# A change to a kernel

A Trainium2 kernel in raw Bass. Each change is traced through the code before it is run; then its result is given, and at the end why.

## The inputs

From the reference program:

~~~python
D_MODEL = 1024
BATCH = 1
SEQ = 512
DEPTH = 1
CHUNK = 64
N_MEM = 256
EPS = 1e-6
ROPE_THETA = 10000.0
NEG = -1e30
A_HEADS = 4
A_DK = 64
A_DV = 2 * A_DK
A_QK_W = A_HEADS * 2 * A_DK
A_WIDTH = A_HEADS * A_DV
Q_BLOCK = 128
B_HEADS = 8
B_DH = 64
B_WIDTH = B_HEADS * B_DH
B_LEFT_CHUNKS = 8
B_MAX_REL = 256
X_HEADS = 4
X_DH = D_MODEL // X_HEADS
D_FF = -(-(8 * D_MODEL) // (3 * 256)) * 256
OFF_QA = 0
OFF_KA = OFF_QA + A_QK_W
OFF_VA = OFF_KA + A_QK_W
OFF_QB = OFF_VA + A_WIDTH
OFF_KB = OFF_QB + B_WIDTH
OFF_VB = OFF_KB + B_WIDTH
OFF_GA = OFF_VB + B_WIDTH
OFF_GB = OFF_GA + D_MODEL
IN_COLS = OFF_GB + D_MODEL
GRID_W = 64
CTX_LEN = 256
D_HYENA = 512
D_GLA = D_MODEL - D_HYENA
GLA_HEADS = 4
GLA_DK = D_GLA // 2
GLA_DV = D_GLA
GLA_HEAD_DK = GLA_DK // GLA_HEADS
GLA_HEAD_DV = GLA_DV // GLA_HEADS
GATE_RANK = 16
GATE_NORMALIZER = 16.0
GLA_CHUNK = 64
SHORT_CONV = 3
FILTER_EMB = 33
FILTER_BANDS = (FILTER_EMB - 1) // 2
FILTER_HIDDEN = 64
FAST_DECAY_PCT = 0.3
def setup_inputs(seed=0):
    out = dict(first_inputs(seed))
    for name, value in second_inputs(seed + 1).items():
        if name != "x":
            out[name + "_2"] = value
    return out
def setup_inputs(seed=0):
    import zlib
    import numpy as np
    out = dict(_drawn_inputs(seed))
    spreads = {}
    factors = {'lam_k1': 3.595,
     'lam_q2': 3.807,
     'rel_bias': 8.0,
     'norm_cross_g': 8.0,
     'norm_mem_g': 6.595,
     'ctx_2': 3.68,
     'c_ctx_2': 4.791,
     'conv_b_2': 3.777,
     'gk_b_fwd_2': 8.0,
     'gk_w_bwd_2': 3.787,
     'gk_b_bwd_2': 8.0,
     'gla_norm_2': 8.0,
     'norm_ffn_g': 5.65,
     'norm_mlp_2': 3.799}
    for name, (base, spread) in spreads.items():
        noise = np.random.default_rng([zlib.crc32(name.encode()), seed]).standard_normal(out[name].shape)
        drawn = base * np.exp(spread * noise) if base else spread * noise
        out[name] = __import__('jax').numpy.asarray(drawn.astype(out[name].dtype))
    for name, factor in factors.items():
        out[name] = (out[name] * factor).astype(out[name].dtype)
    return out
~~~

## The kernel

This version passes the check below. Parts that the changes do not touch are left out, as marked.

~~~python
from contextlib import ExitStack
import concourse.bass as bass
import numpy as np
from concourse import mybir
ALU = mybir.AluOpType
ACT = mybir.ActivationFunctionType
AX = mybir.AxisListType
F32 = mybir.dt.float32
F32R = mybir.dt.float32r
P = 128
D = 1024
DT = D // P
S = 512
ST = S // P
MEM = 256
EPS = 1e-6
# ... lines 17 to 19 left out
A_HEADS, A_DK = 4, 64
B_HEADS, B_DH = 8, 64
X_HEADS = 4
# ... lines 23 to 26 left out
MAX_REL = 256
REL = 2 * MAX_REL + 1
# ... lines 29 to 40 left out
SLOTS = 3
SLAB_KT = 8
VEC_ROWS = [("norm_mix_g", 8), ("norm_cross_g", 8), ("norm_mem_g", 8), ("norm_ffn_g", 8),
# ... lines 44 to 47 left out
VEC_AT, _at = {}, 0
for _name, _n in VEC_ROWS:
    VEC_AT[_name] = _at
    _at += _n
VECS = _at
VEC_SPLIT = VEC_AT["b_ada_2"]
class Stage:
    def __init__(self, name, n, kt, source, unroll=3):
        self.name, self.n, self.kt, self.source, self.unroll, self.base = name, n, kt, source, unroll, 0
class Pos:
    def __init__(self, stage, it, j, lo):
        self.it, self.j, self.lo = it, j, lo
        self.pair = it * (stage.unroll // 2) + (lo + j) // 2
        self.i = it * stage.unroll + (lo + j)
        b = stage.base + lo + j
        self.slot = b % SLOTS
        self.turn = it * (stage.unroll // SLOTS) + b // SLOTS
        self.u = self.i + stage.base
def each_unit(eng, stage, body, lo=0, hi=None):
    hi = stage.n if hi is None else hi
    k = stage.unroll
    start = lo
    if stage.base + lo < SLOTS:
        for j in range(k):
            body(Pos(stage, 0, j, lo))
        start = lo + k
    n = (hi - start) // k
    if n >= 2:
        with eng.Fori(0, n, 1) as it:
            for j in range(k):
                body(Pos(stage, it, j, start))
        start += n * k
    for j in range(hi - start):
        body(Pos(stage, j // k, j % k, start))
class Own:
    def __init__(self, eng, sem):
        self.eng, self.sem, self.n, self.at = eng, sem, 0, 0
# ... lines 85 to 89 left out
    def step(self, ins):
        self.mark(ins)
        self.settle()
# ... lines 93 to 96 left out
def build(nc, t, out):
    ctx = ExitStack()
    with ctx:
        top = [16512]
        def place(name, shape, dt=F32, at=None):
# ... lines 102 to 107 left out
        def sem(name):
            return ctx.enter_context(nc.semaphore(name))
# ... lines 110 to 114 left out
        hH = place("hH", [P, DT, S], F32R)
        hL = place("hL", [P, DT, S], F32R)
        r_at = top[0]
        r = place("r", [P, S])
        acc = place("acc", [P, S])
        tmp = [place(f"tmp{i}", [P, S]) for i in range(4)]
        ident = place("ident", [P, P])
        ones = place("ones", [P, P])
        swap = place("swap", [P, P])
        anti = place("anti", [P, P])
        vec = place("vec", [P, VECS])
# ... lines 126 to 129 left out
        lam_parts = place("lam_parts", [P, 4, A_DK])
# ... lines 131 to 136 left out
        def z(name, kb, shape, dt=F32):
            return place(name, shape, dt, at=Z + int(kb * 1024))
        def hz(name, kb, shape, dt=F32):
            return place(name, shape, dt, at=h_at + int(kb * 1024))
        qA = z("qA", 0, [P, 4, S])
        kA = z("kA", 8, [P, 4, S])
        qB = z("qB", 16, [P, 4, S])
# ... lines 144 to 148 left out
        rope = z("rope", 64, [P, 2, S])
        vecload = z("vecload", 68, [P, 2, P])
        bias_t = z("bias_t", 80, [P, B_HEADS, S])
# ... lines 152 to 154 left out
        rel_ext = z("rel_ext", 16, [B_HEADS, 768])
# ... lines 156 to 166 left out
        rm = z("rm", 88, [P, MEM])
        kc = z("kc", 48, [P, DT, MEM])
        vc = z("vc", 56, [P, 2, D])
        qc = z("qc", 64, [P, DT, S])
        oH = z("oH", 0, [P, DT, S], F32R)
        oL = z("oL", 16, [P, DT, S], F32R)
# ... lines 173 to 176 left out
        ctxtok = z("ctxtok", 88, [P, 2, D])
        ctxT = z("ctxT", 96, [P, DT, MEM])
        rc = z("rc", 88, [P, MEM])
# ... lines 180 to 237 left out
        ps = ctx.enter_context(nc.psum_tensor("ps", [P, 8, S], F32))
        def bank(i, n=S, m=P):
            return ps[0:m, i, 0:n]
# ... lines 241 to 294 left out
        for s_ in stages:
            s_.base = total
            total += s_.n
        st = {s_.name: s_ for s_ in stages}
# ... lines 299 to 303 left out
        unit_done = sem("unit_done")
        bank_free = sem("bank_free")
        res = {n: sem("res_" + n) for n in
               ("rope", "up", "out", "co", "gu", "dn2", "wo", "m1", "m2_3")}
        tok_in, const_in, vec_in, lam_in, rope_in, rel_in = (
            sem(n) for n in ("tok_in", "const_in", "vec_in", "lam_in", "rope_in", "rel_in"))
        vec_t, vec_ok, x_t, x_sq, x_c, x_acc, stat_sum, stat_v, stat_r = (
            sem(n) for n in ("vec_t", "vec_ok", "x_t", "x_sq", "x_c", "x_acc", "stat_sum",
                             "stat_v", "stat_r"))
        silu_c, rel_ok, rel_out, rel_back, rel_mm, bias_ok = (
            sem(n) for n in ("silu_c", "rel_ok", "rel_out", "rel_back", "rel_mm", "bias_ok"))
        rot_done, roped, v_turned, v_kept, sig_done = (
            sem(n) for n in ("rot_done", "roped", "v_turned", "v_kept", "sig_done"))
        cond_ok, mod_in, mod_mm, lam_exp, lam_ok = (
            sem(n) for n in ("cond_ok", "mod_in", "mod_mm", "lam_exp", "lam_ok"))
        row_out = [sem(f"row_out{i}") for i in range(4)]
        scored, maxed, exped, normed, turned, kept, pv_done, pv_out = (
            {k: sem(f"{k}_{n}") for k in "abc"} for n in
            ("scored", "maxed", "exped", "normed", "turned", "kept", "pv_done", "pv_out"))
        head_sq, head_mm, head_v, head_r = (sem(n) for n in ("head_sq", "head_mm", "head_v", "head_r"))
# ... lines 324 to 330 stand in the diff
        kend_mm, kend_kept, state_mm, state_ok, fb_mm, att_ok, o_mm, o_sq = (
            sem(n) for n in ("kend_mm", "kend_kept", "state_mm", "state_ok", "fb_mm", "att_ok", "o_mm", "o_sq"))
        gh_mm, gh_v, gh_r, gh_y = (sem("gla_head_" + n) for n in ("mm", "v", "r", "y"))
        f_mm, f_arg, f_sin, f_out = (sem("filt_" + n) for n in ("mm", "arg", "sin", "out"))
        ab_done, ab_sq, ab_h, ab_l, nrm_mm, nrm_v, nrm_r = (
            sem(n) for n in ("ab_done", "ab_sq", "ab_h", "ab_l", "nrm_mm", "nrm_v", "nrm_r"))
        w_ok, wt_mm, wt_h, wt_l, y_t, y_h, y_l, yt_mm, y2_ok = (
            sem(n) for n in ("w_ok", "wt_mm", "wt_h", "wt_l", "y_t", "y_h", "y_l", "yt_mm", "y2_ok"))
        fin_h, fin_t, fin_c, fin_out = (sem(n) for n in ("fin_h", "fin_t", "fin_c", "fin_out"))
        STATS = ["x", "mem", "cross", "ctx", "ffn", "fin1", "mix2", "mlp2", "fin2"]
        stat_no = {n: i for i, n in enumerate(STATS)}
        def wide(a):
            return a[:].rearrange("p (a b) c -> p a (b c)", a=2)
        def vcol(name, i=0):
            c = VEC_AT[name]
            if isinstance(i, int):
                return vec[:, c + i:c + i + 1]
            return vec[:, c:c + 8][:, bass.ds(i, 1)]
        ATT = {"a": (A_HEADS * ST, 2, 3), "b": (B_HEADS * ST, 3, 4), "c": (X_HEADS * ST, 3, 4)}
        def keys_of(kind, qt):
            return 2 if kind == "c" else qt + 1
        block = ctx.enter_context(nc.Block())
        CONSTS_IN = 16 * 2 + 5
        @block.sync
        def _(sp):
            sp.dma_start(ident[:], t["k_square"][0]).then_inc(tok_in, 16)
# ... lines 357 to 362 stand in the diff
                        sp.wait_ge(low_done, pos.u - (SLOTS - 1))
                    dst = wide(raw[pos.slot]) if stage.name == "ada" else raw[pos.slot][:, 0:stage.kt, 0:width(stage)]
                    sp.dma_start(dst, stage.source(pos)).then_inc(slab_in[pos.slot], 16)
                each_unit(sp, stage, load, lo, hi)
            for name in ("rope", "va", "qkb", "vb", "gate"):
                stream(st[name])
            sp.wait_ge(const_in, CONSTS_IN)
            for d, name in enumerate(("gk_w_fwd_2", "gk_w_bwd_2")):
                sp.dma_start(gate_w[d * RANK:(d + 1) * RANK, d, :], t[name][0]).then_inc(gate_in, 16)
            stream(st["ada"])
            stream(st["up"], 0, 3)
            sp.wait_ge(pv_out["b"], B_HEADS // 2)
# ... lines 375 to 407 left out
        def _(pool):
# ... lines 409 to 416 left out
            pool.dma_start(hankel[:], bass.AP(bias_dram, MAX_REL - P + 1, [[1, P], [768, B_HEADS], [1, S]])).then_inc(rel_back, 16)
            def low(stage):
                n = width(stage)
                def one(pos):
                    pool.wait_ge(high_done, pos.u + 1)
                    pool.tensor_tensor(WL[pos.slot][:, 0:stage.kt, 0:n], raw[pos.slot][:, 0:stage.kt, 0:n],
                                       WH[pos.slot][:, 0:stage.kt, 0:n].bitcast(F32),
                                       ALU.subtract).then_inc(low_done, 1)
                each_unit(pool, stage, one)
            for stage in stages:
                low(stage)
# ... lines 428 to 444 stand in the diff
                    act.wait_ge(result or unit_done, value)
                n = width(s_)
                act.activation(WH[slot][:, 0:s_.kt, 0:n], raw[slot][:, 0:s_.kt, 0:n],
                               ACT.Copy).then_inc(high_done, 1)
            def follow(stage, after=None, result=None, lo=0):
                def inner(pos):
                    high(stage, pos.slot, pos.turn + 1, result, pos.u + 1)
                    if after:
                        after(pos)
                inside = max(lo, stage.n - SLOTS)
                if inside > lo and stage.n > SLOTS:
                    each_unit(act, stage, inner, lo, inside)
                for i in range(max(inside, lo), stage.n):
                    pos = Pos(stage, i // stage.unroll, i % stage.unroll, 0)
                    high_at(stage.base + i + SLOTS, result)
                    if after:
                        after(pos)
            def high_at(u, result=None):
                if u < len(all_units):
                    high(all_units[u][0], u % SLOTS, u // SLOTS, result, u - SLOTS + 1)
            def prep_tile(n, n0, k, dst, squares):
                act.wait_ge(x_t, n0 + k + 1)
                if k >= 2:
                    act.wait_ge(x_acc, n0 + k - 1)
                act.activation(dst, bank(3 + k % 2, n), ACT.Copy).then_inc(x_c, 1)
                act.wait_ge(x_c, n0 + k + 1)
                act.activation(squares[k % 2][:, 0:n], dst, ACT.Square).then_inc(x_sq, 1)
            def prep(tiles, n0, keep):
                for k in range(DT):
                    prep_tile(tiles * P, n0, k, keep[:, k, :], tmp[2:4])
            def stat(name, dst, n=S):
                act.wait_ge(stat_v, stat_no[name] + 1)
                act.activation(dst[:, 0:n], tmp[3][:, 0:n], ACT.Sqrt).then_inc(stat_r, 1)
            def finish(stat_name):
                stat(stat_name, r)
                for k in range(DT):
                    act.wait_ge(fin_t, k + 1)
                    act.activation(final[:, :, k * P:(k + 1) * P],
                                   bank(3 + k % 2).rearrange("p (t c) -> p t c", c=P), ACT.Copy).then_inc(fin_c, 1)
# ... lines 484 to 498 stand in the diff
                    act.wait_ge(v_turned, n0 + i + 1)
                    act.activation(dst[:, 0:tt, i * P:(i + 1) * P],
                                   bank(5 + (n0 + i) % 2, tt * P).rearrange("p (t c) -> p t c", c=P),
                                   ACT.Copy).then_inc(v_kept, 1)
                return one
            def values(stage, dst, n0, tt=ST):
# ... lines 505 to 525 left out
            def attend(kind):
                items, lag, ahead = ATT[kind]
                comps = 2 if kind == "a" else 1
                for s_ in range(items + lag):
                    if s_ < items:
# ... lines 531 to 533 left out
                        for c in range(comps):
                            j = 2 * (n % 2) + c
                            if kind == "a":
                                src, dst = bank(3 + j, nk), pA[n % 2][:, c, 0:nk]
                                if n >= 2:
                                    act.wait_ge(turned["a"], n - 1)
                                scale = A_DK ** -0.5
                            elif kind == "b":
                                src, dst, scale = pB[n % 4][:, 0:nk], pB[n % 4][:, 0:nk], 1.0
                            else:
                                src, dst, scale = bank(3 + n % 4, nk), pC[n % 4][:, 0:nk], 1.0 / 16
# ... lines 545 to 553 left out
                    if m >= 0:
                        h, qt = m // ST, m % ST
                        kn = keys_of(kind, qt)
                        act.wait_ge(turned[kind], m + 1)
                        if h >= 2:
                            act.wait_ge(pv_done[kind], h - 1)
                        dst = (pcT if kind == "c" else attT)[h % 2]
# ... lines 561 to 588 stand in the diff
                if (pos.lo + pos.j) % 2 == 0:
                    act.wait_ge(bank_free, pos.u + 1)
                    act.activation(tmp[pos.slot][:], tmp[pos.slot][:], ACT.Silu).then_inc(silu_done, 1)
            follow(st["gu"], silu)
            for name in ("dn0", "dn1", "dn2"):
                follow(st[name])
            act.wait_ge(stat_v, stat_no["fin1"] + 1)
            act.activation(r[:], tmp[2][:], ACT.Sqrt).then_inc(stat_r, 1)
# ... lines 597 to 701 left out
        def _(pe):
            def prep_tile(src, tiles, n0, k):
                if k >= 2:
                    pe.wait_ge(x_c, n0 + k - 1)
                for i in range(tiles):
                    ins = pe.transpose(ps[:, 3 + k % 2, i * P:(i + 1) * P], src[:, i, k * P:(k + 1) * P], ident[:])
                ins.then_inc(x_t, 1)
            def prep(src, tiles, n0):
                for k in range(DT):
                    prep_tile(src, tiles, n0, k)
            def stat(name, ready, value, n=S):
                pe.wait_ge(ready, value)
                pe.matmul(bank(7, n), ones[:], acc[:, 0:n], start=True, stop=True).then_inc(stat_sum, 1)
            def unit(pos, stage, rh, rl, n=S, m=P, extra=None):
                pe.wait_ge(low_done, pos.u + 1)
                if not isinstance(pos.u, int) or pos.u >= SLOTS:
                    pe.wait_ge(bank_free, pos.u - (SLOTS - 1))
                for dst, rh_, rl_, n_ in [(bank(pos.slot, n, m), rh, rl, n)] + ([extra(pos)] if extra else []):
                    k = 0
                    for w, a in ((WH, rh_), (WH, rl_), (WL, rh_)):
                        for q in range(stage.kt):
                            ins = pe.matmul(dst, w[pos.slot][:, q, 0:m], a[:, q, :], start=(k == 0),
                                            stop=(k == 3 * stage.kt - 1))
                            k += 1
                ins.then_inc(unit_done, 1)
            def opening(name, rh, rl, order, ready, group):
                stage = st[name]
                first = [Pos(stage, 0, j, 0) for j in range(group)]
                pe.wait_ge(low_done, stage.base + group)
                if stage.base:
                    pe.wait_ge(bank_free, stage.base - SLOTS + group)
                for c, (value, q) in enumerate(order):
                    if value:
                        pe.wait_ge(ready, value)
                    for pos in first:
                        for e, (w, a) in enumerate(((WH, rh), (WH, rl), (WL, rh))):
                            ins = pe.matmul(bank(pos.slot), w[pos.slot][:, q, :], a[:, q, :],
                                            start=(c == 0 and e == 0), stop=(c == stage.kt - 1 and e == 2))
                        if c == stage.kt - 1:
                            ins.then_inc(unit_done, 1)
            def after_opening(name, rh, rl, order, ready, group=1):
                opening(name, rh, rl, order, ready, group)
                units(name, rh, rl, S, group)
            def tiles(n0=0, n=DT):
                return [(n0 + k + 1, k) for k in range(n)]
            def units(name, rh, rl, n=S, lo=0, hi=None):
                stage = st[name]
                each_unit(pe, stage, lambda pos: unit(pos, stage, rh, rl, n), lo, hi)
            def finish(stat_name):
                for k in range(DT):
# ... lines 752 to 754 left out
                    for i in range(ST):
                        ins = pe.transpose(ps[:, 3 + k % 2, i * P:(i + 1) * P], tmp[k % 2][:, i * P:(i + 1) * P], ident[:])
                    ins.then_inc(fin_t, 1)
            pe.wait_ge(tok_in, 32)
# ... lines 759 to 770 stand in the diff
                for b in range(ST):
                    d = ST - 1 - b
                    ins = pe.matmul(ps[:, 5 + h % 2, b * P:(b + 1) * P], hankel[:, h, d * P:(d + 1) * P],
                                    anti[:], start=(b == 0), stop=True, skip_group_check=True)
                ins.then_inc(rel_mm, 1)
            stage = st["rope"]
            for i in range(stage.n + 1):
                if i == 0:
                    opening("rope", hH, hL, tiles(), h_ok, 2)
# ... lines 780 to 805 left out
            def ada(i):
                u = st["ada"].base + i
                pe.wait_ge(low_done, u + 1)
                if i % 4 == 0 and i:
                    pe.wait_ge(bank_free, u)
                for q in range(2):
                    for w in (WH, WL):
                        k = 2 * (i % 4) + q
                        ins = pe.matmul(bank(1, S, 4), cR[:, k, :], wide(w[u % SLOTS])[:, q, :],
                                        start=(k == 0 and w is WH), stop=(k == DT - 1 and w is WL))
# ... lines 816 to 822 stand in the diff
                        q = slice(qt * P, (qt + 1) * P)
                        if kind == "a":
                            if n >= 2:
# ... lines 826 to 832 left out
                        elif kind == "b":
# ... lines 834 to 836 left out
                            ins = pe.matmul(bank(3 + n % 4, nk), qB[rows, h // 2, q], kB[rows, h // 2, 0:nk],
                                            start=True, stop=True)
                        else:
                            if n >= 4:
                                pe.wait_ge(exped["c"], n - 3)
                            for j in range(2):
# ... lines 843 to 849 stand in the diff
                        pe.wait_ge(normed[kind], m + 1)
                        if m >= 2:
                            pe.wait_ge(kept[kind], m - 1)
                        src = {"a": lambda c: pA[m % 2][:, 0, c], "b": lambda c: pB[m % 4][:, c],
                               "c": lambda c: pC[m % 4][:, c]}[kind]
# ... lines 855 to 861 stand in the diff
                            if h >= 1:
                                pe.wait_ge(pv_out["c"], 2 * h)
                            for j in range(2):
# ... lines 865 to 867 left out
                        else:
                            if kind == "a":
                                if h >= 1:
                                    pe.wait_ge(pv_out["a"], h)
                                v, c, rows = vA, slice(h * P, (h + 1) * P), slice(0, P)
                            else:
                                if h >= 2 and h % 2 == 0:
                                    pe.wait_ge(pv_out["b"], h // 2)
                                v, c, rows = vB, slice(h * B_DH, (h + 1) * B_DH), slice(64 * (h % 2), 64 * (h % 2) + 64)
                            for b in range(ST):
# ... lines 878 to 883 stand in the diff
            pe.wait_ge(bias_ok, B_HEADS + 1)
            pe.wait_ge(cond_ok, 1)
# ... lines 886 to 899 stand in the diff
            pe.wait_ge(mod_in, 16)
            for c in range(4):
                ins = pe.transpose(ps[:, 5, c * 48:(c + 1) * 48], mod_rows[:, c, :], ident[0:48, 0:48])
            ins.then_inc(mod_mm, 1)
            opening("out", mgH, mgL, tiles(), res["up"], 1)
            pe.wait_ge(x_acc, 2 * DT)
            pe.matmul(bank(6, MEM), ones[:], mem_acc[:], start=True, stop=True).then_inc(stat_sum, 1)
            units("out", mgH, mgL, S, 1)
            units("mk", memH, memL, MEM, 0, 3)
# ... lines 909 to 921 stand in the diff
            units("gu", hH, hL, S, 1)
            pe.wait_ge(res["gu"], 15)
            units("dn0", fH[:, 0:8], fL[:, 0:8])
            units("dn1", fH[:, 8:15], fL[:, 8:15])
            pe.wait_ge(res["gu"], FT)
            units("dn2", fH[:, 15:22], fL[:, 15:22])
            stat("fin1", res["dn2"], DT)
            pe.matmul(bank(6), ones[:], acc2[:], start=True, stop=True).then_inc(stat_sum, 1)
# ... lines 930 to 1048 left out
            for c in range(HT):
                for tt in range(HT):
                    for j in range(2):
                        src = (tmp[tt][:] if j == 0 else decay[:, tt, :])[:, c * P:(c + 1) * P]
# ... lines 1053 to 1084 left out
        def _(dve):
# ... lines 1086 to 1088 left out
            def stat(name, n=S, at=7):
                dve.wait_ge(stat_sum, stat_no[name] + 1)
                own.step(dve.tensor_scalar(tmp[3][:, 0:n], bank(at, n), 1.0 / D, EPS, ALU.mult, ALU.add))
                dve.reciprocal(tmp[3][:, 0:n], tmp[3][:, 0:n]).then_inc(stat_v, 1)
            def split(src, dh, dl):
                own.step(dve.tensor_scalar(dh, src, 1.0, None, ALU.mult))
                return dve.tensor_tensor(dl, src, dh.bitcast(F32), ALU.subtract)
            def prep(tiles, n0):
                n = tiles * P
                own.step(dve.memset(acc[:], 0.0))
                for k in range(DT):
                    dve.wait_ge(x_sq, n0 + k + 1)
                    dve.tensor_tensor(acc[:, 0:n], acc[:, 0:n], tmp[2 + k % 2][:, 0:n], ALU.add).then_inc(x_acc, 1)
                    dve.wait_ge(x_acc, n0 + k + 1)
            def finish(stat_name, g):
                stat(stat_name)
                dve.wait_ge(stat_r, stat_no[stat_name] + 1)
                for k in range(DT):
                    if k >= 2:
                        dve.wait_ge(fin_t, k - 1)
                    dve.scalar_tensor_tensor(tmp[k % 2][:], x[:, k, :], vcol(g, k), r[:], ALU.mult, ALU.mult).then_inc(fin_h, 1)
            dve.wait_ge(rel_in, 16)
            dve.tensor_copy(rel_ext[:, REL:768], rel_ext[:, REL - 1:REL].to_broadcast([B_HEADS, 768 - REL])).then_inc(rel_ok, 1)
# ... lines 1112 to 1119 stand in the diff
                if k >= 2:
                    dve.wait_ge(h_ok, k - 1)
                own.step(dve.tensor_scalar(tmp[k % 2][:], x[:, k, :], vcol("norm_mix_g", k), None, ALU.mult))
                split(tmp[k % 2][:], hH[:, k, :], hL[:, k, :]).then_inc(h_ok, 1)
            dve.wait_ge(h_ok, DT)
            dve.wait_ge(lam_in, 64)
            for c in range(2):
                own.step(dve.tensor_tensor(lam_parts[:, 2 * c, :], lam_parts[:, 2 * c, :], lam_parts[:, 2 * c + 1, :], ALU.mult))
                dve.reduce_sum(lam_s[:, c:c + 1], lam_parts[:, 2 * c, :], AX.X).then_inc(lam_ok, 1)
# ... lines 1129 to 1149 left out
            def times_r(stage, dst, rr=r, n=S, buffers=None):
                def one(pos):
                    dve.wait_ge(unit_done, pos.u + 1)
                    if buffers:
                        buffers(pos)
                    dve.tensor_tensor(dst(pos), bank(pos.slot, n), rr[:, 0:n], ALU.mult).then_inc(bank_free, 1)
                return one
# ... lines 1157 to 1169 left out
            for half, dst in ((0, qB), (4, kB)):
                for i in range(4):
                    u = st["qkb"].base + half + i
                    dve.wait_ge(unit_done, u + 1)
                    dve.tensor_tensor(dst[:, i, :], bank(u % SLOTS), r[:], ALU.mult).then_inc(bank_free, 1)
            values("vb", 4)
            stage = st["gate"]
            def gate_buffer(pos):
                if not isinstance(pos.i, int) or pos.i >= SLOTS:
                    dve.wait_ge(sig_done, pos.i - (SLOTS - 1))
            each_unit(dve, stage, times_r(stage, lambda pos: tmp[pos.slot][:], buffers=gate_buffer), 0, 3)
# ... lines 1181 to 1187 stand in the diff
                        k = 2 * (n % 4)
                        dve.wait_ge(scored[kind], n + 1)
                        if kind == "a":
                            own.step(dve.tensor_reduce(tiny[:, k:k + 2], ps[:, 3 + 2 * (n % 2):5 + 2 * (n % 2), 0:nk], AX.X, ALU.max))
                            dve.tensor_scalar(tiny[:, k:k + 2], tiny[:, k:k + 2], -(A_DK ** -0.5), None, ALU.mult).then_inc(maxed[kind], 1)
                        elif kind == "b":
                            if n >= 4:
                                dve.wait_ge(turned["b"], n - 3)
                            own.step(dve.tensor_tensor_reduce(
                                out=pB[n % 4][:, 0:nk], in0=bank(3 + n % 4, nk), in1=bias_t[:, h, S - nk:S],
                                scale=float(B_DH) ** -0.5, scalar=-3.0e38, op0=ALU.add, op1=ALU.max,
# ... lines 1199 to 1204 left out
                    if 0 <= n < items:
# ... lines 1206 to 1208 left out
                        if kind == "a":
                            own.step(dve.reciprocal(tiny[:, 8 + k:10 + k], tiny[:, 8 + k:10 + k]))
                            own.step(dve.tensor_scalar(pA[n % 2][:, 1, 0:nk], pA[n % 2][:, 1, 0:nk], tiny[:, 9 + k:10 + k],
                                                       lam_s[:, 7:8], ALU.mult, ALU.mult))
                            dve.scalar_tensor_tensor(pA[n % 2][:, 0, 0:nk], pA[n % 2][:, 0, 0:nk], tiny[:, 8 + k:9 + k],
                                                     pA[n % 2][:, 1, 0:nk], ALU.mult, ALU.add).then_inc(normed[kind], 1)
                        else:
# ... lines 1216 to 1223 stand in the diff
                            dve.tensor_copy(qA[:, h, :], bank(0)).then_inc(pv_out["a"], 1)
                        elif kind == "b" and h % 2 == 1:
                            dve.wait_ge(pv_done["b"], h + 1)
                            dve.tensor_copy(qB[:, h // 2, :], bank(0)).then_inc(pv_out["b"], 1)
                        elif kind == "c":
                            dve.wait_ge(pv_done["c"], h + 1)
                            for j in range(2):
                                own.step(dve.tensor_copy(tmp[j][:], bank(j)))
                                own.step(dve.tensor_scalar(oH[:, 2 * h + j, :], tmp[j][:], 1.0, None, ALU.mult))
# ... lines 1233 to 1256 stand in the diff
                own.mark(dve.tensor_scalar(m, m, vcol("norm_mem_g", k), None, ALU.mult))
                own.settle()
                own.step(split(m, memH[:, k, :], memL[:, k, :]))
                dve.tensor_tensor(mem_acc[:], mem_acc[:], mem_sq[k % 2][:], ALU.add).then_inc(x_acc, 1)
                dve.wait_ge(x_acc, 8 + k + 1)
            own.step(dve.memset(mem_acc[:], 0.0))
            for k in range(DT):
                for half in range(2):
                    u = st["up"].base + 2 * k + half
                    dve.wait_ge(unit_done, u + 1)
                    dve.tensor_tensor(tmp[2 * half][:], bank(u % SLOTS), gates[:, half * DT + k, :], ALU.mult).then_inc(bank_free, 1)
# ... lines 1268 to 1274 left out
            def residual(stage, scale=None, g=None, squares=True, done=None, second=None):
                per = (4 if g else 4 if second else 1) if squares else 0
                if squares:
                    own.step(dve.memset(acc[:], 0.0))
                n0 = own.n
                def one(pos):
                    own.group(n0, pos.i, per)
                    xm = x[:, bass.ds(pos.i, 1), :][:, 0]
                    dve.wait_ge(unit_done, pos.u + 1)
                    if scale is None:
                        dve.tensor_tensor(xm, bank(pos.slot), xm, ALU.add).then_inc(bank_free, 1)
                    else:
                        dve.scalar_tensor_tensor(xm, bank(pos.slot), scale(pos.i), xm, ALU.mult, ALU.add).then_inc(bank_free, 1)
                    taken(pos.u)
                    if not squares:
                        return
                    own.mark(dve.tensor_tensor(tmp[0][:], xm, xm, ALU.mult))
                    if second:
                        own.step(dve.tensor_scalar(tmp[1][:], xm, vcol(second, pos.i), None, ALU.mult))
                        own.step(dve.tensor_tensor(tmp[1][:], tmp[1][:], tmp[1][:], ALU.mult))
                        own.mark(dve.tensor_tensor(acc2[:], acc2[:], tmp[1][:], ALU.add))
                    if g is None:
                        own.settle()
                        dve.tensor_tensor(acc[:], acc[:], tmp[0][:], ALU.add).then_inc(res[done], 1)
                        dve.wait_ge(res[done], pos.i + 1)
                        return
                    own.step(dve.tensor_scalar(tmp[1][:], xm, vcol(g, pos.i), None, ALU.mult))
                    own.mark(dve.tensor_tensor(acc[:], acc[:], tmp[0][:], ALU.add))
                    h_, l_ = (y_[:, bass.ds(pos.i, 1), :][:, 0] for y_ in (hH, hL))
                    split(tmp[1][:], h_, l_).then_inc(res[done], 1)
                    dve.wait_ge(res[done], pos.i + 1)
                each_unit(dve, stage, one)
                own.leave(n0 + per * stage.n)
            dve.wait_ge(mod_mm, 1)
            for c in range(2):
                own.step(dve.tensor_tensor(mod[:, :, c], ps[:, 5, c * 48:(c + 1) * 48],
                                           vec[:, VEC_AT["b_ada_2"]:VEC_AT["b_ada_2"] + 48], ALU.add))
                ins = dve.tensor_tensor(mod[:, :, c], ps[:, 5, (2 + c) * 48:(3 + c) * 48], mod[:, :, c], ALU.add)
# ... lines 1313 to 1321 stand in the diff
            stat("cross")
            each_unit(dve, stage, one, 3)
# ... lines 1324 to 1340 stand in the diff
            n0 = own.n
            def swiglu(pos):
                dve.wait_ge(unit_done, pos.u + 1)
                if (pos.lo + pos.j) % 2 == 0:
                    dve.tensor_tensor(tmp[pos.slot][:], bank(pos.slot), r[:], ALU.mult).then_inc(bank_free, 1)
                else:
                    own.group(n0, pos.pair, 2)
                    dve.tensor_tensor(tmp[3][:], bank(pos.slot), r[:], ALU.mult).then_inc(bank_free, 1)
# ... lines 1349 to 1529 left out
            def conv(tile, dst):
                src = hy[:, tile, :]
# ... lines 1532 to 1614 left out
            for name, q in (("m1_0", 0), ("m1_1", 1), ("m2_0", 0), ("m1_2", 2), ("m2_1", 1), ("m1_3", 3),
# ... lines 1616 to 1618 left out
                else:
                    residual(st[name], lambda i: mod[:, 40:48, 0][:, bass.ds(i, 1)], squares=(q == 3),
                             done="m2_3" if q == 3 else None)
# ... lines 1622 to 1676 left out
    for i, (shape, dtype) in enumerate(_OUTS):
# ... lines 1678 to 1683 left out
~~~

## The check

Each version is built for the chip and then run in the instruction-level simulator with its race detector on. The run must end, and the outputs must be finite and agree with the reference within bounds. A version can fail by a data race, a semaphore race, a deadlock, NaN or inf, wrong values, a read of memory that it has not written, or a refusal by the build. The simulator fills memory that was never written with NaN and refuses most reads of bytes that still belong to an earlier tile. The race detector takes semaphore waits and drains, with what follows from them, as order. Queue order serves between TensorE's matmuls and transposes, except in the row-tile case below; on another engine it does not order a compute instruction's write after an earlier compute instruction's read, whatever the distance. It also counts as data races, when nothing orders them, two engines on one PSUM bank and 32-partition quadrant, reads included; two matmuls from different row tiles of one tiling mode into one bank and quadrant; and two Pool instructions in which different Q7 cores both read or both write the same 16 partitions, the cores being counted from each operand's start partition. A wait on an engine's compute instruction covers its earlier compute instructions. Most reads of SBUF or PSUM bytes last written under another tensor's name are refused, padding included.

## Change 1, to the kernel above

~~~diff
--- before.py
+++ after.py
@@ -324,7 +324,7 @@
         y_ok, silu_done, mem_in, own_v, own_a, mod_ok = (
             sem(n) for n in ("y_ok", "silu_done", "mem_in", "own_v", "own_a", "mod_ok"))
         ctx_in, gate_in, gla_in, filt_in = (sem(n) for n in ("ctx_in", "gate_in", "gla_in", "filt_in"))
-        h_ok = sem("h_ok")
+        h_ok, y_high, head_n = sem("h_ok"), sem("y_high"), sem("head_n")
         md_t, md_h, md_ok = (sem(n) for n in ("md_t", "md_h", "md_ok"))
         g_mm, g_y, g_ln, g_cum, g_ex, g_arg, g_ex2, g_qk, g_done = (
             sem("gla_" + n) for n in ("mm", "y", "ln", "cum", "ex", "arg", "ex2", "qk", "done"))
@@ -357,6 +357,17 @@
             sp.dma_start(tok[:], t["x"][0].rearrange("(t p) d -> p t d", p=P)).then_inc(tok_in, 16)
             for k, dst in enumerate((swap, anti)):
                 sp.dma_start(dst[:], t["k_square"][1 + k]).then_inc(const_in, 16)
+            sp.dma_start(rel_ext[:, 0:REL], t["rel_bias"][0]).then_inc(rel_in, 16)
+            for name, n in VEC_ROWS:
+                c = VEC_AT[name]
+                side, c = (0, c) if c < VEC_SPLIT else (1, c - VEC_SPLIT)
+                src = t[name]
+                while len(src.shape) > 1:
+                    src = src.rearrange("a b -> (a b)") if len(src.shape) == 2 else src.rearrange("a b c -> (a b c)")
+                sp.dma_start(vecload[c:c + n, side, :], src.rearrange("(n p) -> n p", p=P)).then_inc(vec_in, 16)
+            sp.dma_start(rope[:], t["k_rope"].rearrange("a p s -> p a s")).then_inc(rope_in, 16)
+            for k, name in enumerate(("lam_q1", "lam_k1", "lam_q2", "lam_k2")):
+                sp.dma_start(lam_parts[:, k, :], t[name][0].partition_broadcast(P)).then_inc(lam_in, 16)
             def stream(stage, lo=0, hi=None):
                 def load(pos):
                     if not isinstance(pos.u, int) or pos.u >= SLOTS:
@@ -428,17 +439,6 @@
         @block.scalar
         def _(act):
             own = Own(act, own_a)
-            act.dma_start(rel_ext[:, 0:REL], t["rel_bias"][0]).then_inc(rel_in, 16)
-            for name, n in VEC_ROWS:
-                c = VEC_AT[name]
-                side, c = (0, c) if c < VEC_SPLIT else (1, c - VEC_SPLIT)
-                src = t[name]
-                while len(src.shape) > 1:
-                    src = src.rearrange("a b -> (a b)") if len(src.shape) == 2 else src.rearrange("a b c -> (a b c)")
-                act.dma_start(vecload[c:c + n, side, :], src.rearrange("(n p) -> n p", p=P)).then_inc(vec_in, 16)
-            act.dma_start(rope[:], t["k_rope"].rearrange("a p s -> p a s")).then_inc(rope_in, 16)
-            for k, name in enumerate(("lam_q1", "lam_k1", "lam_q2", "lam_k2")):
-                act.dma_start(lam_parts[:, k, :], t[name][0].partition_broadcast(P)).then_inc(lam_in, 16)
             def high(s_, slot, turn, result=None, value=None):
                 act.wait_ge(slab_in[slot], turn * 16 + 16)
                 if value is not None:
@@ -484,15 +484,15 @@
             for u in range(SLOTS):
                 high(st["rope"], u, 0)
             prep(ST, 0, x)
+            stat("x", r)
+            for h in range(B_HEADS):
+                act.wait_ge(rel_mm, h + 1)
+                act.activation(bias_t[:, h, :], bank(5 + h % 2), ACT.Copy, scale=float(B_DH) ** 0.5).then_inc(bias_ok, 1)
             act.wait_ge(vec_ok, 1)
             act.activation(cS[:, :, 0], vec[:, VEC_AT["c_2"]:VEC_AT["c_2"] + DT], ACT.Silu).then_inc(silu_c, 1)
             act.activation(cS[:, :, 1], vec[:, VEC_AT["c_ctx_2"]:VEC_AT["c_ctx_2"] + DT], ACT.Silu).then_inc(silu_c, 1)
             act.wait_ge(lam_ok, 2)
             act.activation(lam_s[:, 2:4], lam_s[:, 0:2], ACT.Exp).then_inc(lam_exp, 1)
-            stat("x", r)
-            for h in range(B_HEADS):
-                act.wait_ge(rel_mm, h + 1)
-                act.activation(bias_t[:, h, :], bank(5 + h % 2), ACT.Copy, scale=float(B_DH) ** 0.5).then_inc(bias_ok, 1)
             follow(st["rope"])
             def keep_v(dst, n0, which, tt=ST):
                 def one(i):
@@ -561,28 +561,36 @@
                         act.activation(dst[:, 0:kn, qt * P:(qt + 1) * P],
                                        bank((7, 2)[m % 2], kn * P).rearrange("p (t c) -> p t c", c=P),
                                        ACT.Copy).then_inc(kept[kind], 1)
+                    if kind == "b" and s_ % ST == 0 and s_ // ST < A_HEADS:
+                        h = s_ // ST
+                        act.wait_ge(head_v, h + 1)
+                        act.activation(tmp[h][:], tmp[h][:], ACT.Sqrt).then_inc(head_r, 1)
             attend("a")
             attend("b")
+            act.wait_ge(pv_out["b"], B_HEADS // 2)
+            act.wait_ge(head_n, 1)
+            for k in range(DT):
+                act.activation(hH[:, k, :], (qA if k < 4 else qB)[:, k % 4, :], ACT.Copy).then_inc(y_high, 1)
             for i in range(4):
                 act.wait_ge(row_out[i], 16 * 3)
             act.dma_start(mod_rows[:], mod_dram[:, :].rearrange("c (m p) -> m c p", p=P)).then_inc(mod_in, 16)
-            for h in range(A_HEADS):
-                act.wait_ge(head_v, h + 1)
-                act.activation(tmp[h][:], tmp[h][:], ACT.Sqrt).then_inc(head_r, 1)
             for i in range(2 * DT):
                 high_at(st["up"].base + i + SLOTS)
                 if i % 2 and i > 1:
                     prep_tile(MEM, 8, i // 2 - 1, mem_t[(i // 2 - 1) % 2][:], mem_sq)
             prep_tile(MEM, 8, DT - 1, mem_t[(DT - 1) % 2][:], mem_sq)
+            stat("mem", rm, MEM)
             follow(st["out"])
-            stat("mem", rm, MEM)
             stat("cross", r)
             follow(st["mk"])
             values(st["mv"], vc, 8, 2)
-            follow(st["cq"])
+            for i in range(DT):
+                high_at(st["cq"].base + i + SLOTS)
+                if i:
+                    prep_tile(MEM, 16, i - 1, ctxT[:, i - 1, :], tmp[2:4])
+            prep_tile(MEM, 16, DT - 1, ctxT[:, DT - 1, :], tmp[2:4])
+            stat("ctx", rc, MEM)
             attend("c")
-            prep(2, 16, ctxT)
-            stat("ctx", rc, MEM)
             follow(st["co"])
             stat("ffn", r)
             def silu(pos):
@@ -759,12 +767,11 @@
             prep(tok, ST, 0)
             pe.wait_ge(const_in, CONSTS_IN)
             pe.wait_ge(vec_in, 16 * len(VEC_ROWS))
-            pe.transpose(ps[:, 5, 0:VEC_SPLIT], vecload[0:VEC_SPLIT, 0, :], ident[0:VEC_SPLIT, 0:VEC_SPLIT])
+            pe.transpose(ps[:, 0, 0:VEC_SPLIT], vecload[0:VEC_SPLIT, 0, :], ident[0:VEC_SPLIT, 0:VEC_SPLIT])
             n = VECS - VEC_SPLIT
-            pe.transpose(ps[:, 6, 0:n], vecload[0:n, 1, :], ident[0:n, 0:n]).then_inc(vec_t, 1)
+            pe.transpose(ps[:, 1, 0:n], vecload[0:n, 1, :], ident[0:n, 0:n]).then_inc(vec_t, 1)
             stat("x", x_acc, DT)
             pe.wait_ge(rel_back, 16)
-            pe.wait_ge(vec_ok, 1)
             for h in range(B_HEADS):
                 if h >= 2:
                     pe.wait_ge(bias_ok, h - 1)
@@ -816,7 +823,7 @@
                 ins.then_inc(unit_done, 1)
             def attend(kind):
                 items, lag, _ahead = ATT[kind]
-                for s_ in range(items + lag + 1):
+                for s_ in range(items + lag + 2):
                     if s_ < items:
                         n, h, qt = s_, s_ // ST, s_ % ST
                         nk = keys_of(kind, qt) * P
@@ -843,7 +850,12 @@
                                 ins = pe.matmul(bank(3 + n % 4, nk), qc[:, 2 * h + j, q], kc[:, 2 * h + j, :],
                                                 start=(j == 0), stop=(j == 1))
                         ins.then_inc(scored[kind], 1)
-                        if kind != "c":
+                        head = s_ // ST if kind == "b" and s_ % ST == 0 and s_ // ST < A_HEADS else None
+                        if head is not None:
+                            pe.wait_ge(head_sq, head + 1)
+                            pe.wait_ge(bank_free, st["ada"].base + A_HEADS * ST + s_)
+                            pe.matmul(bank(1), ones[:], tmp[head][:], start=True, stop=True).then_inc(head_mm, 1)
+                        elif kind != "c":
                             ada(s_ + (0 if kind == "a" else A_HEADS * ST))
                     m = s_ - lag
                     if 0 <= m < items:
@@ -855,7 +867,7 @@
                         for b in range(keys_of(kind, m % ST)):
                             ins = pe.transpose(ps[:, (7, 2)[m % 2], b * P:(b + 1) * P], src(slice(b * P, (b + 1) * P)), ident[:])
                         ins.then_inc(turned[kind], 1)
-                    if m >= 1 and m % ST == 0:
+                    if m >= ST and m % ST == 1:
                         h = m // ST - 1
                         pe.wait_ge(kept[kind], ST * (h + 1))
                         if kind == "c":
@@ -878,6 +890,9 @@
                                 ins = pe.matmul(ps[rows, 0, b * P:S], v[:, b, c], attT[h % 2][:, b, b * P:S],
                                                 start=(b == 0), stop=True, skip_group_check=True)
                         ins.then_inc(pv_done[kind], 1)
+                    if s_ < items and head is not None:
+                        pe.wait_ge(head_v, head + 1)
+                        ada(A_HEADS * ST + s_)
             pe.wait_ge(bank_free, st["ada"].base)
             pe.wait_ge(roped, 8)
             pe.wait_ge(v_kept, 8)
@@ -886,14 +901,15 @@
             attend("a")
             pe.wait_ge(pv_out["a"], A_HEADS)
             attend("b")
-            for h in range(A_HEADS):
-                pe.wait_ge(head_sq, h + 1)
-                pe.matmul(bank(3 + h), ones[:], tmp[h][:], start=True, stop=True).then_inc(head_mm, 1)
-            pe.wait_ge(y_ok, 2)
-            pe.wait_ge(mem_in, 16)
             stage = st["up"]
             for i in range(2 * DT):
                 c = slice(4 * (i % 2), 4 * (i % 2) + 4)
+                if i == 0:
+                    opening("up", hH[:, c], hL[:, c], tiles(0, 4), y_ok, 1)
+                    continue
+                if i == 1:
+                    pe.wait_ge(y_ok, DT)
+                    pe.wait_ge(mem_in, 16)
                 unit(Pos(stage, i // 6, i % 6, 0), stage, hH[:, c], hL[:, c])
                 if i % 2:
                     prep_tile(memtok, 2, 8, i // 2)
@@ -909,13 +925,17 @@
             stat("cross", res["out"], DT)
             units("mk", memH, memL, MEM, 3)
             values("mv", memH, memL, 8, MEM)
-            units("cq", hH, hL)
+            for i in range(DT):
+                unit(Pos(st["cq"], i // 3, i % 3, 0), st["cq"], hH, hL)
+                if i == 1:
+                    pe.wait_ge(ctx_in, 16)
+                if i:
+                    prep_tile(ctxtok, 2, 16, i - 1)
+            prep_tile(ctxtok, 2, 16, DT - 1)
+            stat("ctx", x_acc, 3 * DT, MEM)
             pe.wait_ge(bank_free, st["co"].base)
             pe.wait_ge(v_kept, 16)
             attend("c")
-            pe.wait_ge(ctx_in, 16)
-            prep(ctxtok, 2, 16)
-            stat("ctx", x_acc, 3 * DT, MEM)
             after_opening("co", oH, oL, tiles(), pv_out["c"])
             opening("gu", hH, hL, tiles(), res["co"], 1)
             stat("ffn", res["co"], DT)
@@ -1112,8 +1132,8 @@
             prep(ST, 0)
             stat("x")
             dve.wait_ge(vec_t, 1)
-            own.step(dve.tensor_copy(vec[:, 0:VEC_SPLIT], ps[:, 5, 0:VEC_SPLIT]))
-            own.step(dve.tensor_copy(vec[:, VEC_SPLIT:VECS], ps[:, 6, 0:VECS - VEC_SPLIT]))
+            own.step(dve.tensor_copy(vec[:, 0:VEC_SPLIT], ps[:, 0, 0:VEC_SPLIT]))
+            own.step(dve.tensor_copy(vec[:, VEC_SPLIT:VECS], ps[:, 1, 0:VECS - VEC_SPLIT]))
             dve.tensor_scalar(vcol("subln_g"), vcol("subln_g"), 1.0 - LAM_INIT, None, ALU.mult).then_inc(vec_ok, 1)
             dve.wait_ge(vec_ok, 1)
             for k in range(DT):
@@ -1181,7 +1201,7 @@
             each_unit(dve, stage, times_r(stage, lambda pos: tmp[pos.slot][:], buffers=gate_buffer), 3)
             def attend(kind):
                 items, lag, _ahead = ATT[kind]
-                for s_ in range(items + 1 + (lag + ST + 3)):
+                for s_ in range(items + lag + 5):
                     if s_ < items:
                         n, h, qt = s_, s_ // ST, s_ % ST
                         nk = keys_of(kind, qt) * P
@@ -1216,8 +1236,19 @@
                             own.step(dve.reciprocal(tiny[:, 8 + k:9 + k], tiny[:, 8 + k:9 + k]))
                             p = (pB if kind == "b" else pC)[n % 4][:, 0:nk]
                             dve.tensor_scalar(p, p, tiny[:, 8 + k:9 + k], None, ALU.mult).then_inc(normed[kind], 1)
-                    m = s_ - lag - 2
-                    if m >= 1 and m % ST == 0 and m // ST <= items // ST:
+                    if kind == "b" and s_ % ST == 0 and s_ // ST < A_HEADS:
+                        h = s_ // ST
+                        dve.wait_ge(head_mm, h + 1)
+                        own.step(dve.tensor_scalar(tmp[h][:], bank(1), 1.0 / P, EPS, ALU.mult, ALU.add))
+                        dve.reciprocal(tmp[h][:], tmp[h][:]).then_inc(head_v, 1)
+                    if kind == "b" and s_ % ST == 2 and s_ // ST < A_HEADS:
+                        h = s_ // ST
+                        dve.wait_ge(head_r, h + 1)
+                        ins = dve.scalar_tensor_tensor(qA[:, h, :], qA[:, h, :], vcol("subln_g"), tmp[h][:], ALU.mult, ALU.mult)
+                        if h == A_HEADS - 1:
+                            ins.then_inc(head_n, 1)
+                    m = s_ - lag - 3
+                    if m >= ST and m % ST == 1 and m // ST <= items // ST:
                         h = m // ST - 1
                         if kind == "a":
                             dve.wait_ge(pv_done["a"], h + 1)
@@ -1233,24 +1264,15 @@
                                 dve.tensor_tensor(oL[:, 2 * h + j, :], tmp[j][:], oH[:, 2 * h + j, :].bitcast(F32),
                                                   ALU.subtract).then_inc(pv_out["c"], 1)
             attend("a")
-            attend("b")
             dve.wait_ge(pv_out["a"], A_HEADS)
             for h in range(A_HEADS):
                 dve.tensor_tensor(tmp[h][:], qA[:, h, :], qA[:, h, :], ALU.mult).then_inc(head_sq, 1)
-            dve.wait_ge(pv_out["b"], B_HEADS // 2)
-            for k in range(4):
-                ins = split(qB[:, k, :], hH[:, 4 + k, :], hL[:, 4 + k, :])
-            ins.then_inc(y_ok, 1)
-            for h in range(A_HEADS):
-                dve.wait_ge(head_mm, h + 1)
-                own.step(dve.tensor_scalar(tmp[h][:], bank(3 + h), 1.0 / P, EPS, ALU.mult, ALU.add))
-                dve.reciprocal(tmp[h][:], tmp[h][:]).then_inc(head_v, 1)
-            for h in range(A_HEADS):
-                dve.wait_ge(head_r, h + 1)
-                own.step(dve.scalar_tensor_tensor(qA[:, h, :], qA[:, h, :], vcol("subln_g"), tmp[h][:], ALU.mult, ALU.mult))
-                ins = split(qA[:, h, :], hH[:, h, :], hL[:, h, :])
-            ins.then_inc(y_ok, 1)
-            dve.wait_ge(y_ok, 2)
+            attend("b")
+            for k in range(DT):
+                dve.wait_ge(y_high, k + 1)
+                dve.tensor_tensor(hL[:, k, :], (qA if k < 4 else qB)[:, k % 4, :], hH[:, k, :].bitcast(F32),
+                                  ALU.subtract).then_inc(y_ok, 1)
+            dve.wait_ge(y_ok, DT)
             def memory_tile(k):
                 m = mem_t[k % 2][:]
                 dve.wait_ge(x_sq, 8 + k + 1)
@@ -1313,9 +1335,13 @@
                 if c == 0:
                     own.step(ins)
             ins.then_inc(mod_ok, 1)
-            residual(st["out"], g="norm_cross_g", done="out")
             stat("mem", MEM, 6)
             dve.wait_ge(stat_r, 2)
+            residual(st["out"], g="norm_cross_g", done="out")
+            def context_tile(k):
+                dve.wait_ge(x_sq, 16 + k + 1)
+                dve.tensor_tensor(acc[:, 0:MEM], acc[:, 0:MEM], tmp[2 + k % 2][:, 0:MEM], ALU.add).then_inc(x_acc, 1)
+                dve.wait_ge(x_acc, 16 + k + 1)
             stage = st["mk"]
             one = times_r(stage, lambda pos: kc[:, bass.ds(pos.i, 1), :][:, 0], rm, MEM)
             each_unit(dve, stage, one, 0, 3)
@@ -1324,17 +1350,23 @@
             values("mv", 8, rm, MEM)
             dve.wait_ge(stat_r, 3)
             stage = st["cq"]
-            each_unit(dve, stage, times_r(stage, lambda pos: qc[:, bass.ds(pos.i, 1), :][:, 0]))
+            own.step(dve.memset(acc[:], 0.0))
+            for i in range(DT + 1):
+                if i < DT:
+                    u = stage.base + i
+                    dve.wait_ge(unit_done, u + 1)
+                    dve.tensor_tensor(qc[:, i, :], bank(u % SLOTS), r[:], ALU.mult).then_inc(bank_free, 1)
+                if i:
+                    context_tile(i - 1)
+            stat("ctx", MEM)
+            dve.wait_ge(stat_r, stat_no["ctx"] + 1)
             attend("c")
-            prep(2, 16)
-            stat("ctx", MEM)
             for c, (name, m, col) in enumerate((("norm_mix_2", 8, 0), ("norm_mix_2", 8, 1), ("norm_mlp_2", 32, 0))):
                 own.mark(dve.scalar_tensor_tensor(gain[:, c, :], mod[:, m:m + DT, col], 1.0,
                                                   vec[:, VEC_AT[name]:VEC_AT[name] + DT], ALU.add, ALU.mult))
             own.settle()
             c = VEC_AT["norm_final_g"]
             own.step(dve.tensor_tensor(gain[:, 3, :], gain[:, 0, :], vec[:, c:c + DT], ALU.mult))
-            dve.wait_ge(stat_r, stat_no["ctx"] + 1)
             residual(st["co"], g="norm_ffn_g", done="co")
             stat("ffn")
             dve.wait_ge(stat_r, stat_no["ffn"] + 1)
~~~

### Trace

1. Hunks in order.
 - Semaphores: adds `y_high`, `head_n`.
 - sync/scalar: the `rel_ext`, `vecload`, `rope` and `lam_parts` loads move from the ACT queue to the SP queue.
 - ACT start: `stat("x", r)` and eight `bias_t` copies move ahead of the Silu and Exp work.
 - ACT attend: head Sqrt on `tmp[h]` moves inside `b`; then eight `hH` writes with `y_high`. `stat("mem")` precedes `follow("out")`; context prep is woven into `cq`.
 - PE: `vec` transposes move from banks 5, 6 to 0, 1; `vec_ok` wait removed; PV shifts to `m % ST == 1`; head matmul in bank 1; `up` gets an opening; context transposes move into `cq`.
 - DVE: matching edits, with `hL` alone written per tile.

2. SP loads. `tok_in` still gets 32; `vec_in`, `lam_in` (64), `rel_in` and `rope_in` keep their counts. They precede `stream`, so none waits on `low_done`. They are plain copies, which the Trainium skill's DMA page allows from SP as from ACT.

3. Removed `pe.wait_ge(vec_ok, 1)`. It protected banks 5 and 6, which the bias matmuls reuse. With `vec` in banks 0 and 1, does the rope opening overwrite them before DVE reads? `opening("rope", hH, hL, tiles(), h_ok, 2)` waits `h_ok >= 1` before its first matmul, and DVE passes `dve.wait_ge(vec_ok, 1)` before any `h_ok`. The two copies are settled by `own.step`. Banks 5 and 6 have no earlier printed user. Closed by the `h_ok` wait.

4. ACT reorder. `stat("x")` needs `stat_v` 1, which DVE gives before `vec_t`. Bias h needs `rel_mm`, whose printed PE waits are `rel_back` and `bias_ok`. Neither needs Silu or Exp, and `lam_ok` comes later from DVE without needing ACT's Exp. No cycle appears.

5. PE PV trips. For `a` (16 items, lag 2) the range ends at s_=19, m=17, h=3. For `b` the last is s_=36, m=33, h=7. First `a` trip: m=5, h=0, s_=7, `kept` 4. DVE has m=s_-lag-3, range items+lag+5, so last m=items+1: h=3 or 7, matching.
 Does PE wait on a DVE step that needs PE further on? For `a`, PV h at PE step 4h+7 needs `pv_out` h, made at DVE step 4h+6, which needs scores through 4h+6. For `b`, PV 2 at step 16 needs `pv_out` 1, made at DVE step 15 after PV 1 at PE step 12. For `c`, PE step 4h+8 against DVE step 4h+7. All are earlier. ACT's copy for head 2 needs `pv_done` 1, already issued at m=5.

6. Bank 1 sharing. At `b` s_=0 PE waits `head_sq` 1 and `bank_free >= ada.base + 16`, so all sixteen earlier ada units are drained. The head matmul writes bank 1, DVE reads it, `reciprocal(...).then_inc(head_v, 1)`, and PE waits `head_v` before `ada(16)`. At s_=12 the values are `head_sq` 4 and `ada.base + 28`. Ada starts a fresh group at i % 4 == 0, so its `start` clears correctly. The two accumulations never interleave.
 The lines that drain ada are left out. The old PE wait already required draining the preceding group before starting the next.

7. Could the head chain deadlock? DVE step s_ waits `head_mm`, issued by PE right after the score of the same step. PE's later transposes need `normed` for s_-3 and `kept` of earlier tiles. At s_=8, PV h=0 needs `kept` 4, tiles 0..3, copied by ACT at step 6. ACT waits `head_v` only after its own copy. DVE waits `head_r` two steps later, at s_=2, 6, 10, 14. No cycle in printed waits.

8. `tmp[h]` and `qA`. Squares are written after `attend("a")` rather than after `b`. Earlier ACT gate reads of `tmp` are covered because DVE consumed ACT's softmax results. PE reads after `head_sq`; DVE overwrites after `head_mm`; ACT Sqrt follows `head_v`; the `qA` product follows `head_r`. The last product increments `head_n`, covering all four. ACT waits it before reading `qA`; DVE's later `qA` reads follow `y_high`.

9. New `hH` write. ACT Copy from fp32 to F32R is the form already used for `WH`. ACT waits `pv_out["b"]` 4, so PV reads are finished. DVE forms `hL` after `y_high` k+1. The `up` opening waits `y_ok` 1..4 for q 0..3, and i=1 waits 8. Its target bank is safe whichever slot it has: y_ok follows ACT's last `kept` reads and DVE's last bank 0 copies. `mem_in` moves to i=1, before the first memory transpose.

10. Earlier memory statistic. PE order is mod transposes, `opening("out")`, `x_acc` 16, bank 6. The out slabs 0..2 come from ACT's `high_at` loop before `stat("mem")`. DVE computes `mod`, then the statistic, then waits `stat_r` 2 before residual. Bank 0..2 can hold out unit 0 meanwhile. Does early `rm` at 88 KiB hit a live `mgH`/`mgL`? Their placement is left out; no printed line shows overlap.

11. Context in `cq`. PE runs unit i then tile i-1; ACT raises slab i+3 after unit i then takes tile i-1; DVE drains unit i then accumulates tile i-1. Tile 2 on PE needs `x_c` 17; ACT needs `x_acc` 17, from tile 0. Tile 7 reaches `x_acc` 24. Banks 3, 4 are apart from slots 0..2.
 ACT's write of `tmp[3]` after its own Sqrt read looks like an unordered WAR. It closes through later `high_done`, Pool, `low_done`, PE, and the `x_t` 18 wait. PE mv transposes precede `x_t` 17 on its queue.

12. Bank 7. The context sum is read by DVE before `attend("c")`; the first transpose into bank 7 waits `normed["c"]`, a later DVE instruction. Banks 3 and 4 are safe since PE waited `x_acc` 24. `acc` is cleared after `stat_sum` 3 and again after `stat_sum` 4. Stat order remains mem, cross, ctx, ffn.

13. Is `ctxtok` loaded early enough? The SP wait for it is left out, as are the `c` buffers relative to `ctxT` and `rc`. `ctxtok`, `rm` and `rc` share 88 KiB: `rc` is written after every `ctxtok` transpose, but the load's wait after `rm` is unseen. No printed line makes a fault.

14. Weighing: no certain fault emerges. The riskiest new access is the head sum in ada's bank 1, closed by the `bank_free` and `head_v` waits. Remaining risk lies in hidden overlays and the context load's wait. A pass is forecast.

Verdict before the run: it passes the check (chance of passing: 77 in 100).

### Result

The version failed with a data race.

~~~text
PsumBankConflict: PSUM bank conflict (core 0): DVE READ(ps) and the earlier PE WRITE(ps) both use PSUM bank 1, partitions 0-31, and nothing orders them: the earlier instruction is PE instruction #2633 and engine DVE is only synchronized with PE instructions through #2622.
Prior Instruction I-6878 :  PE Matmult out=[dt.float32@ps_set+512:[[4096, 128], [1, 512]]] in=[dt.float32r@oL_123_set+1536:[[4096, 128], [1, 512]], dt.float32r@WH1_53_set+384:[[1024, 128], [1, 128]]] start_tensor_calc=False stop_tensor_calc=False tile_size=(128, 128) tile_position=(0, 0) 
Current Instruction I-11892 : DVE TensorCopy out=[dt.float32@tmp1_64_set:[[512, 128], [1, 512]]] in=[dt.float32@ps_set+512:[[4096, 128], [1, 512]]]  update:S[own_v]++1
~~~

## Trying a fix

DVE's `tensor_copy(tmp[j][:], bank(j))` with j=1 reads bank 1, while PE #2633 is the `co` opening there: `oL` offset 1536 is q=3, second product, ten matmuls after the opening's first. That puts #2622 just before the opening, so DVE is synchronized only through the last PV. Before PV of head 3 PE has waited `pv_out["c"]` 6, so q 0 to 5 run at once and overwrite head 3's result. Formerly `stat("ctx", x_acc, 3 * DT, MEM)` followed `attend("c")` and held PE until DVE had finished its own; the change moved it into `cq`. PE needs count 8 before its first `co` matmul, since bank 1 is copied between counts 7 and 8. The printed `up` opening is covered by `y_ok`, which follows `pv_out["b"]` 4.

~~~diff
--- before.py
+++ after.py
@@ -937,4 +937,5 @@
             pe.wait_ge(v_kept, 16)
             attend("c")
+            pe.wait_ge(pv_out["c"], 2 * X_HEADS)
             after_opening("co", oH, oL, tiles(), pv_out["c"])
             opening("gu", hH, hL, tiles(), res["co"], 1)
~~~

Four heads give two increments each, so count 8 follows both last bank copies and settles every PV read before `co` starts. All PV work is already issued by then, and DVE needs nothing later from PE to reach 8, so no deadlock arises. The context work stays in `cq`. The remaining risk is a later fault that this one hid, likely in unprinted overlays of `ctxT` or `rc`. A pass is favoured. Chance of passing: 82 in 100.

The patched version passed the check.

The pass confirms that waiting for 8 orders head 3's bank copies before `co`. It cures the fault: the opening writes bank 1, and count 8 is the first of `pv_out["c"]` that follows the last copy from it. The wait asks for slightly more than the bank needs, since DVE also forms the last `oH` and `oL` tile between that copy and count 8. Given up is the overlap of its early tiles with DVE's work on head 3; the opening's own `pv_out["c"]` waits now pass at once. The context work stays in `cq`. The patched version was not run on a chip.

## Why change 1 failed

The waits inside `opening` on `pv_out["c"]`, from 1 to 8, show that `oH` and `oL` tiles exist. They are input waits. A bank that held another phase's result may be written only after its last reader, and `bank_free` does not count DVE's attention copies. Before the change, `x_acc` counts that DVE made after its own `attend("c")` supplied that order.

A chip would likely be harmed (not run): the first matmul has `start=True` and can overwrite head 3's result, and the Trainium skill's PSUM page says that simultaneous access to a bank and quadrant raises an error and corrupts reads.

The trace in hindsight. Step 12 went wrong by omission. It followed the moved context statistic through "Bank 7" and said that banks 3 and 4 are safe, but never asked what now stands between `attend("c")` and `after_opening("co", oH, oL, tiles(), pv_out["c"])`. Step 11 likewise treated the move only at its destination, `cq`.

The diff printed the removed lines directly above that opening: `pe.wait_ge(ctx_in, 16)`, `prep(ctxtok, 2, 16)` and `stat("ctx", x_acc, 3 * DT, MEM)`. Setting the opening's per-tile waits beside DVE's `bank(j)` copies would have shown the gap.

Step 14 therefore ranked the head sum in bank 1 as the riskiest access, when the unguarded use of that bank came later, in `co`. The step and lag counts in step 5 recount correctly.

To carry over. When a block is moved out from between a phase that leaves results in PSUM and later code that reuses those banks, list the waits that leave with it. Check that the waits that remain, before the later code or inside it, cover the last read of each bank before its first write there, not only the readiness of its inputs.
